# Filler transposes on the tensor engine in the mixture-of-experts phase, with the loop helper and waits they use

A Trainium2 kernel in raw Bass, reviewed for correctness before it was run.

## The reference

~~~python
import math
import jax, jax.numpy as jnp
from jax import lax
import numpy as np
D_MODEL = 1024
BATCH = 1
SEQ = 512
DEPTH = 2
DEC_BATCH = 8
DEC_SEQ = 4
PAST_LEN = 1024
PAGE_SIZE = 128
N_ATTN_LAYERS = (DEPTH + 1) // 2
N_CONV_LAYERS = DEPTH // 2
A_WIDTH = D_MODEL // 2
HD_A = 64
H_A = A_WIDTH // (2 * HD_A)
DK_A = 2 * HD_A
DV_A = 2 * HD_A
B_WIDTH = D_MODEL - A_WIDTH
CONV_B_WIDTH = 31
C_WIDTH = D_MODEL
CONV_C_WIDTH = 3
IN_EVEN = 3 * A_WIDTH + 2 * B_WIDTH
N_GROUPS = 4
EXPERTS_PER_GROUP = 8
N_EXPERTS = N_GROUPS * EXPERTS_PER_GROUP
TOP_K_IN_GROUP = 2
F_EXPERT = 512
MOE_BLOCK = 128
Q_BLOCK = 128
ALIBI_MAX = 8.0
EPS = 1e-6
NEG_BIG = -1e30
kernel_name = 'hybrid_diffattn_conformer_shortconv_hmoe_step'
def rmsnorm(x, g):
    x32 = x.astype(jnp.float32)
    y = x32 * lax.rsqrt(jnp.mean(x32 * x32, axis=-1, keepdims=True) + EPS)
    return (y * g.astype(jnp.float32)).astype(x.dtype)
def layernorm(x, g, b):
    x32 = x.astype(jnp.float32)
    mu = jnp.mean(x32, axis=-1, keepdims=True)
    xc = x32 - mu
    y = xc * lax.rsqrt(jnp.mean(xc * xc, axis=-1, keepdims=True) + EPS)
    return (y * g.astype(jnp.float32) + b.astype(jnp.float32)).astype(x.dtype)
def causal_dwconv(u, buf, w):
    xp = jnp.concatenate([buf.astype(u.dtype), u], axis=1)
    y = lax.conv_general_dilated(xp, w.astype(u.dtype), window_strides=(1,), padding='VALID',
                                 dimension_numbers=('NWC', 'WIO', 'NWC'), feature_group_count=u.shape[-1])
    new_buf = xp[:, xp.shape[1] - (w.shape[0] - 1):]
    return y, new_buf
def ada_mod(c, w, b):
    return jnp.split(jax.nn.silu(c) @ w + b, 6, axis=-1)
def modulate(x, g, shift, scale):
    return rmsnorm(x, g) * (1 + scale[:, None, :]) + shift[:, None, :]
def diff_attn_core(q, k, v, q_pos, k_pos, lam):
    slopes = jnp.exp2(-ALIBI_MAX * jnp.arange(1, H_A + 1, dtype=jnp.float32) / H_A)
    dist = (q_pos[:, None] - k_pos[None, :]).astype(jnp.float32)
    bias = -slopes[:, None, None] * jnp.abs(dist)
    causal = dist >= 0
    scale = HD_A ** -0.5
    def attn_map(qa, ka):
        s = jnp.einsum('bqhd,bkhd->bhqk', qa, ka).astype(jnp.float32) * scale + bias
        return jax.nn.softmax(jnp.where(causal, s, NEG_BIG), axis=-1)
    p = attn_map(q[..., :HD_A], k[..., :HD_A]) - lam * attn_map(q[..., HD_A:], k[..., HD_A:])
    return jnp.einsum('bhqk,bkhd->bqhd', p.astype(v.dtype), v)
def even_mixer(h, k_past, v_past, conv_buf, w_in, q_gain, k_gain, lam_q1, lam_k1, lam_q2, lam_k2,
               lam_init, sub_gain, cb_w, cb_b, cb_ln_g, cb_ln_b, w_out):
    bn, t, _ = h.shape
    proj = h @ w_in
    q, k, v, ga, gb = jnp.split(proj, [A_WIDTH, 2 * A_WIDTH, 3 * A_WIDTH, 3 * A_WIDTH + B_WIDTH], axis=-1)
    q = rmsnorm(q.reshape(bn, t, H_A, 2, HD_A), q_gain).reshape(bn, t, H_A, DK_A)
    k = rmsnorm(k.reshape(bn, t, H_A, 2, HD_A), k_gain).reshape(bn, t, H_A, DK_A)
    v = v.reshape(bn, t, H_A, DV_A)
    lam = (jnp.exp(jnp.sum((lam_q1 * lam_k1).astype(jnp.float32)))
           - jnp.exp(jnp.sum((lam_q2 * lam_k2).astype(jnp.float32))) + lam_init)
    if k_past is None:
        pos = jnp.arange(t, dtype=jnp.int32)
        nb = t // Q_BLOCK
        qb = jnp.moveaxis(q.reshape(bn, nb, Q_BLOCK, H_A, DK_A), 1, 0)
        pb = pos.reshape(nb, Q_BLOCK)
        ob = lax.map(lambda a: diff_attn_core(a[0], k, v, a[1], pos, lam), (qb, pb))
        o = jnp.moveaxis(ob, 0, 1).reshape(bn, t, H_A, DV_A)
    else:
        past = k_past.shape[1]
        k_all = jnp.concatenate([k_past.astype(k.dtype), k], axis=1)
        v_all = jnp.concatenate([v_past.astype(v.dtype), v], axis=1)
        k_pos = jnp.arange(past + t, dtype=jnp.int32)
        q_pos = past + jnp.arange(t, dtype=jnp.int32)
        o = diff_attn_core(q, k_all, v_all, q_pos, k_pos, lam)
    o = (rmsnorm(o, sub_gain) * (1.0 - lam_init)).reshape(bn, t, A_WIDTH)
    u = ga * jax.nn.sigmoid(gb)
    cv, new_buf = causal_dwconv(u, conv_buf, cb_w)
    cv = jax.nn.silu(layernorm(cv + cb_b, cb_ln_g, cb_ln_b))
    out = jnp.concatenate([o, cv], axis=-1) @ w_out
    return out, k, v, new_buf
def odd_mixer(h, conv_buf, w_in, conv_w, w_out):
    bg, cg, hx = jnp.split(h @ w_in, 3, axis=-1)
    y, new_buf = causal_dwconv(cg * hx, conv_buf, conv_w)
    return (bg * y) @ w_out, new_buf
def hier_moe(x, w_group, b_group, w_router, b_router, w_gate_up, w_down):
    bn, t, d = x.shape
    xf = x.reshape(-1, d)
    n = xf.shape[0]
    g_logits = (xf @ w_group).astype(jnp.float32) + b_group
    g_idx = jnp.argmax(g_logits, axis=-1)
    g_w = jnp.take_along_axis(jax.nn.softmax(g_logits, axis=-1), g_idx[:, None], axis=-1)
    e_logits = ((xf @ w_router).astype(jnp.float32) + b_router).reshape(n, N_GROUPS, EXPERTS_PER_GROUP)
    e_in_group = jnp.take_along_axis(e_logits, g_idx[:, None, None], axis=1)[:, 0]
    top_v, top_i = lax.top_k(e_in_group, TOP_K_IN_GROUP)
    weights = g_w * jax.nn.softmax(top_v, axis=-1)
    expert = (g_idx[:, None] * EXPERTS_PER_GROUP + top_i).reshape(-1).astype(jnp.int32)
    nk = n * TOP_K_IN_GROUP
    order = jnp.argsort(expert)
    e_sorted = expert[order]
    tok_sorted = order // TOP_K_IN_GROUP
    w_sorted = weights.reshape(-1)[order]
    sizes = jnp.bincount(expert, length=N_EXPERTS).astype(jnp.int32)
    padded = ((sizes + MOE_BLOCK - 1) // MOE_BLOCK) * MOE_BLOCK
    pad_end = jnp.cumsum(padded)
    pad_start = pad_end - padded
    start = jnp.cumsum(sizes) - sizes
    dest = pad_start[e_sorted] + jnp.arange(nk, dtype=jnp.int32) - start[e_sorted]
    n_blocks = (nk + MOE_BLOCK - 1) // MOE_BLOCK + N_EXPERTS
    xp = jnp.zeros((n_blocks * MOE_BLOCK, d), x.dtype).at[dest].set(xf[tok_sorted])
    block_e = jnp.minimum(jnp.searchsorted(pad_end, jnp.arange(n_blocks, dtype=jnp.int32) * MOE_BLOCK, side='right'),
                          N_EXPERTS - 1)
    def expert_block(a):
        xb, e = a
        gate, up = jnp.split(xb @ w_gate_up[e], 2, axis=-1)
        return (jax.nn.silu(gate) * up) @ w_down[e]
    yp = lax.map(expert_block, (xp.reshape(n_blocks, MOE_BLOCK, d), block_e)).reshape(-1, d)
    y = jax.ops.segment_sum(yp[dest] * w_sorted[:, None].astype(x.dtype), tok_sorted, num_segments=n)
    return y.reshape(bn, t, d)
def setup_inputs(seed: int = 0) -> dict:
    key = jax.random.key(seed)
    ks = iter(jax.random.split(key, 40))
    f32 = jnp.float32
    def nrm(shape, scale):
        return jax.random.normal(next(ks), shape, f32) * scale
    def gain(shape):
        return 1.0 + nrm(shape, 0.05)
    n_pages = PAST_LEN // PAGE_SIZE
    n_pool = (DEC_BATCH * n_pages * 5) // 4
    d = D_MODEL
    inp = {}
    inp['x_prompt'] = nrm((BATCH, SEQ, d), 1.0)
    inp['x_sample'] = nrm((DEC_BATCH, DEC_SEQ, d), 1.0)
    inp['cache_k'] = nrm((N_ATTN_LAYERS, n_pool, PAGE_SIZE, H_A, DK_A), 1.0)
    inp['cache_v'] = nrm((N_ATTN_LAYERS, n_pool, PAGE_SIZE, H_A, DV_A), 1.0)
    inp['state_conv_b'] = nrm((N_ATTN_LAYERS, DEC_BATCH, CONV_B_WIDTH - 1, B_WIDTH), 0.5)
    inp['state_conv_c'] = nrm((N_CONV_LAYERS, DEC_BATCH, CONV_C_WIDTH - 1, C_WIDTH), 0.5)
    inp['page_table'] = jax.random.permutation(next(ks), n_pool)[: DEC_BATCH * n_pages].reshape(
        DEC_BATCH, n_pages).astype(jnp.int32)
    inp['c_prompt'] = nrm((BATCH, d), 1.0)
    inp['c_sample'] = nrm((DEC_BATCH, d), 1.0)
    inp['norm_mix_g'] = gain((DEPTH, d))
    inp['norm_ffn_g'] = gain((DEPTH, d))
    inp['w_ada'] = nrm((DEPTH, d, 6 * d), 0.02)
    inp['b_ada'] = nrm((DEPTH, 6 * d), 0.01)
    inp['w_in_a'] = nrm((N_ATTN_LAYERS, d, IN_EVEN), d ** -0.5)
    inp['q_norm_g'] = gain((N_ATTN_LAYERS, 2, HD_A))
    inp['k_norm_g'] = gain((N_ATTN_LAYERS, 2, HD_A))
    inp['lam_q1'] = nrm((N_ATTN_LAYERS, HD_A), 0.1)
    inp['lam_k1'] = nrm((N_ATTN_LAYERS, HD_A), 0.1)
    inp['lam_q2'] = nrm((N_ATTN_LAYERS, HD_A), 0.1)
    inp['lam_k2'] = nrm((N_ATTN_LAYERS, HD_A), 0.1)
    inp['subln_g'] = gain((N_ATTN_LAYERS, DV_A))
    inp['convb_w'] = nrm((N_ATTN_LAYERS, CONV_B_WIDTH, 1, B_WIDTH), CONV_B_WIDTH ** -0.5)
    inp['convb_b'] = nrm((N_ATTN_LAYERS, B_WIDTH), 0.01)
    inp['convb_ln_g'] = gain((N_ATTN_LAYERS, B_WIDTH))
    inp['convb_ln_b'] = nrm((N_ATTN_LAYERS, B_WIDTH), 0.01)
    inp['w_out_a'] = nrm((N_ATTN_LAYERS, A_WIDTH + B_WIDTH, d), (A_WIDTH + B_WIDTH) ** -0.5)
    inp['w_in_c'] = nrm((N_CONV_LAYERS, d, 3 * C_WIDTH), d ** -0.5)
    inp['convc_w'] = nrm((N_CONV_LAYERS, CONV_C_WIDTH, 1, C_WIDTH), CONV_C_WIDTH ** -0.5)
    inp['w_out_c'] = nrm((N_CONV_LAYERS, C_WIDTH, d), C_WIDTH ** -0.5)
    inp['w_group'] = nrm((DEPTH, d, N_GROUPS), d ** -0.5)
    inp['b_group'] = nrm((DEPTH, N_GROUPS), 0.01)
    inp['w_router'] = nrm((DEPTH, d, N_EXPERTS), d ** -0.5)
    inp['b_router'] = nrm((DEPTH, N_EXPERTS), 0.01)
    inp['w_gate_up'] = nrm((DEPTH, N_EXPERTS, d, 2 * F_EXPERT), d ** -0.5)
    inp['w_down'] = nrm((DEPTH, N_EXPERTS, F_EXPERT, d), F_EXPERT ** -0.5)
    return inp
def reference(x_prompt, x_sample, cache_k, cache_v, state_conv_b, state_conv_c, page_table, c_prompt, c_sample,
              norm_mix_g, norm_ffn_g, w_ada, b_ada, w_in_a, q_norm_g, k_norm_g, lam_q1, lam_k1, lam_q2, lam_k2,
              subln_g, convb_w, convb_b, convb_ln_g, convb_ln_b, w_out_a, w_in_c, convc_w, w_out_c,
              w_group, b_group, w_router, b_router, w_gate_up, w_down):
    xp, xs = x_prompt, x_sample
    bp, bs = xp.shape[0], xs.shape[0]
    k_p, v_p, k_s, v_s, cb_p, cb_s, cc_p, cc_s = [], [], [], [], [], [], [], []
    for l in range(DEPTH):
        sh1p, sc1p, g1p, sh2p, sc2p, g2p = ada_mod(c_prompt, w_ada[l], b_ada[l])
        sh1s, sc1s, g1s, sh2s, sc2s, g2s = ada_mod(c_sample, w_ada[l], b_ada[l])
        hp = modulate(xp, norm_mix_g[l], sh1p, sc1p)
        hs = modulate(xs, norm_mix_g[l], sh1s, sc1s)
        i = l // 2
        if l % 2 == 0:
            lam_init = 0.8 - 0.6 * math.exp(-0.3 * l)
            prm = (w_in_a[i], q_norm_g[i], k_norm_g[i], lam_q1[i], lam_k1[i], lam_q2[i], lam_k2[i], lam_init,
                   subln_g[i], convb_w[i], convb_b[i], convb_ln_g[i], convb_ln_b[i], w_out_a[i])
            zero_buf = jnp.zeros((bp, CONV_B_WIDTH - 1, B_WIDTH), xp.dtype)
            op, kp_new, vp_new, bufp = even_mixer(hp, None, None, zero_buf, *prm)
            k_past = cache_k[i][page_table].reshape(bs, -1, H_A, DK_A)
            v_past = cache_v[i][page_table].reshape(bs, -1, H_A, DV_A)
            os_, ks_new, vs_new, bufs = even_mixer(hs, k_past, v_past, state_conv_b[i], *prm)
            k_p.append(kp_new)
            v_p.append(vp_new)
            k_s.append(ks_new)
            v_s.append(vs_new)
            cb_p.append(bufp)
            cb_s.append(bufs)
        else:
            zero_buf = jnp.zeros((bp, CONV_C_WIDTH - 1, C_WIDTH), xp.dtype)
            op, bufp = odd_mixer(hp, zero_buf, w_in_c[i], convc_w[i], w_out_c[i])
            os_, bufs = odd_mixer(hs, state_conv_c[i], w_in_c[i], convc_w[i], w_out_c[i])
            cc_p.append(bufp)
            cc_s.append(bufs)
        xp = xp + g1p[:, None, :] * op
        xs = xs + g1s[:, None, :] * os_
        hp = modulate(xp, norm_ffn_g[l], sh2p, sc2p)
        hs = modulate(xs, norm_ffn_g[l], sh2s, sc2s)
        moe_prm = (w_group[l], b_group[l], w_router[l], b_router[l], w_gate_up[l], w_down[l])
        xp = xp + g2p[:, None, :] * hier_moe(hp, *moe_prm)
        xs = xs + g2s[:, None, :] * hier_moe(hs, *moe_prm)
    return (xp, xs, jnp.stack(k_p), jnp.stack(v_p), jnp.stack(k_s), jnp.stack(v_s),
            jnp.stack(cb_p), jnp.stack(cb_s), jnp.stack(cc_p), jnp.stack(cc_s))
_drawn_inputs = setup_inputs
def setup_inputs(seed=0):
    import zlib
    import numpy as np
    out = dict(_drawn_inputs(seed))
    spreads = {}
    factors = {'q_norm_g': 3.147,
     'subln_g': 2.814,
     'convb_b': 8.0,
     'convb_ln_b': 25.515,
     'b_group': 24.671,
     'b_router': 14.873,
     'convb_ln_g': 3.912}
    for name, (base, spread) in spreads.items():
        noise = np.random.default_rng([zlib.crc32(name.encode()), seed]).standard_normal(out[name].shape)
        drawn = base * np.exp(spread * noise) if base else spread * noise
        out[name] = __import__('jax').numpy.asarray(drawn.astype(out[name].dtype))
    for name, factor in factors.items():
        out[name] = (out[name] * factor).astype(out[name].dtype)
    return out
~~~

## The kernel before

This version passed the check below.

Parts that the change does not touch are left out, as marked.

~~~python
from contextlib import ExitStack
import numpy as np
import concourse.bass as bass
from concourse import mybir
F32 = mybir.dt.float32
I32 = mybir.dt.int32
ALU = mybir.AluOpType
ACT = mybir.ActivationFunctionType
AX = mybir.AxisListType.X
P = 128
D = 1024
KD = D // P
TP, NSEQ, TS = 512, 8, 4
NS = NSEQ * TS
T = TP + NS
NT = TP // P + 1
LS = NT - 1
H, HD = 4, 64
PAST, PAGE = 1024, 128
NPG = PAST // PAGE
BW = 31
PAD = BW - 1
E, G, EG = 32, 4, 8
FE = 512
CAP = 64
XC = 32
NB = 1 + 16
assert CAP + XC * (NB - 1) >= T
PAIRS = E // 2
XTRA = 2 * (2 * T // XC)
XR = -(-(E * CAP + (XTRA + NB - 1) * XC) // P) * P
BIG = 1e30
EPS = 1e-6
LAM_INIT = 0.2
NR = E + G
MODS = 6
SLOT = 4096
NSLOT = 6
# ... lines 39 to 60 left out
def slot_numbers():
    return np.tile(np.arange(NB * CAP, dtype=np.float32), (P, 1))
# ... lines 63 to 80 left out
W_PRM, W_C, W_LAM = 0, 512, 1536
W_U, W_US, W_CV, W_V, W_RAW, W_SG = 0, 2168, 3256, 5432, 7992, 9528
W_N = W_SG + T
W_PT, W_E = W_RAW, W_CV
W_QB, W_S, W_KT, W_PS, W_OS, W_CM = 1216, 2240, 3296, 7992, 8568, 9592
W_RN = W_US
W_VP, W_CG, W_Y3, W_VS, W_VK, W_VN, W_ST = 0, 514, 1602, 2146, 2530, 2546, 3072
W_AP, W_BP, W_AS, W_BS = 4096, 5120, 6144, 7168
# ... lines 89 to 91 left out
W_XG, W_XT, W_HH, W_HT, W_Y = 0, 2048, 4096, 4608, 5120
W_XG2, W_XT2, W_HH2, W_HT2, W_Y2, W_G2 = 6144, 7168, 7680, 7936, 8192, 8704
W_ROW = 2048
W_AR = W_US + 512
W_G, W_YB, W_SC, W_GS = 0, 1024, 2048, 8192
W_RA, W_RB = 9760, 8448
assert W_RA + KD * NS <= W_N and W_RB + KD * NS <= W_G2 and R_EX + 6 * 48 <= W_BP and W_G2 + D <= W_RA
def hybrid_step(nc, a, o):
    with ExitStack() as ctx:
        def sb(name, shape, dt=F32):
            return ctx.enter_context(nc.sbuf_tensor(name, shape, dt))
        def sem(name):
            return ctx.enter_context(nc.semaphore(name))
        ring = sb("ring", [P, NSLOT, SLOT])
        X = sb("X", [P, NT, D])
        Hb = sb("Hb", [P, NT, D])
        hT = sb("hT", [P, KD, T])
        W = sb("W", [P, W_N])
        C = sb("C", [P, NC])
# ... lines 111 to 124 left out
        ps = ctx.enter_context(nc.psum_tensor("ps", [P, 8, 512], F32))
        x_dram = nc.dram_tensor("x_rows", (XR, D), F32).ap()
        ident, ones, upper = C[:, C_ID:C_ID + P], C[:, C_ONE:C_ONE + P], C[:, C_UP:C_UP + P]
        epsc = C[:, C_EPS:C_EPS + 1]
        bT = prm[:, 0:96]
# ... lines 130 to 149 left out
        QT = hflat[:, 0:H * T].rearrange("p (h t) -> p h t", h=H)
        KT = hflat[:, H * T:2 * H * T].rearrange("p (h t) -> p h t", h=H)
# ... lines 152 to 162 left out
        def whole(i):
            return out_units.index((1, i)) + 1
        def h_row(l, i):
            if l and i < LS:
                return ring[:, 4, D * i:D * i + D]
            return Hb[0:P if i < LS else NS, i, :]
        def y_pair(i, k):
            at = 2 * i + k
            r = P if i < LS else NS
            if i < 2:
                return hflat[0:r, D * at:D * at + D]
            if i < LS:
                return W[0:r, D * (at - 4):D * (at - 4) + D]
            return tflat[0:r, D * (1 + k):D * (2 + k)]
        def store_rows(eng, at, y, done_sem, parts=2):
            r, n = P // parts, D // parts
            for z in range(parts):
                eng.dma_start(x_dram[at, n * z:n * z + n], y[r * z:r * z + r, :]).then_inc(done_sem, 16)
        SMP_U, SMP_QKV, SMP_WO, SMP_IN = 0, 2, (5, 13), 7
        smp_rows = (W[0:P, W_RB:W_RB + 512], W[0:P, W_RB + 512:W_RB + 1024], sq)
        smp_rows_wo = (W[0:P, W_GS + D:W_GS + D + 512], W[0:P, 3072:3584])
        smp_done = [W[0:P, at:at + 4 * 3 * NS].rearrange("p (q s t) -> p q s t", q=4, s=3) for at in (W_RB + 1024, W_RB)]
        def rows(i):
            return P if i < LS else NS
        def toks(i):
            return slice(P * i, P * i + rows(i))
        def mod(l, m):
            return modT[:, MODS * KD * l + KD * m:MODS * KD * l + KD * m + KD, :]
        slot_in = [sem(f"slot_in{s}") for s in range(NSLOT)]
        v_in = [sem(f"v_in{j}") for j in range(2)]
        phase_end = sem("phase_end")
        S = {n: sem(n) for n in (
            "params_in x_in page_in c_tr c_ev smp_mm smp_ok ada_mm row_ok row_tr prm_tr lam_sum lam_exp ada_ev "
            "u_mm u_sig u_ok u_state st_tr st_ev conv un_ok uo_tr uo_ev "
            "tok_mm tok_copy tok_sq tok_ss tok_root tok_n tok_g tok_tr tok_ev kv_out "
            "bias_in at_s at_b at_m at_e at_p at_tr at_pt at_o at_ov "
            "sp_q sp_kt sp_eva sp_evd sp_s sp_new sp_d sp_exp sp_pt sp_ptev sp_ov sp_oev sp_ot sp_h "
            "on_sq on_mm on_root on_ok ln_mm ln_x ln_sq ln_root ln_n out_dma "
            "bch_mm cg_ok z_ok vs_in vs_tr vs_ok vo_tr vo_ok dve carried rows_set pad_set c_in misc_in route_in").split()}
        per_layer = dict(rms1_sum=NT, rms1_root=1, rms1_inv=1, rms2_sum=NT, rms2_root=NT, xn_a=2, xn_d=3, tr1=KD + 1,
                         ev1a=4, ev1d=5, gate_mm=1, gate_ev=4, wo_mm=2 * NT, wo_mul=2 * NT, wo_add=2 * NT, bc_mm=1,
                         bc_ev=8, rep_ok=4, h_ok=NT, disp=32 * NT, tr2=2 * LS + 1, ev2a=2 * LS + 1, lg_mm=1,
                         r_dif=1, r_exp=1, r_ok=1, cnt_mm=1, idx_ok=1, bounds=1, gate2_mm=1,
                         gate2_ev=4, y_w1=NT, y_add=NT)
        L = {n: sem(n) for n in per_layer}
        def layer_wait(eng, l, name, n):
            eng.wait_ge(L[name], per_layer[name] * l + n)
        M = {n: sem("m_" + n) for n in "xt_mm xa_ok xd_ok g0_mm gu_mm silu_ok h_ok ht_mm ht_ok down_mm y_ok".split()}
        x_in, y_out = ([sem(f"{n}{j}") for j in range(2)] for n in ("x_rows_in", "y_rows_out"))
        y_in = [sem(f"y_pair_in{i}") for i in range(NT)]
        F = {n: sem("f_" + n) for n in "gathered products act dve stored".split()}
        AHEAD = 2
        steps = [(c, k) for c in range(4) for k in range(BW + 1)]
        WITH_U, WITH_QK = 18, 8
        def conv_done(c, k):
            return steps.index((c, k)) + 1
        order_v = (0, 1, 2, 3, 4, 6, 7, 5)
        seq = 16 * NPG
        in0 = [16 + 5 * seq] * 2 + [112, 112, 128, 112]
        ADA, ADA0 = 4 * NSLOT, 4
        def ada_slot(n):
            return 2 + n if n < ADA0 else (5, 2, 3, 4)[n % 4]
        def ada_in(n):
            return 16 if n < ADA0 else 16 * (n // 4 + 1 + (n % 4 > 0))
        in1 = [in0[s] + 16 * PAIRS + (32 if s < 2 else 16) for s in range(NSLOT)]
        base_in = [in0, in1]
        def linker(eng, name):
            n = [0]
            def link(ins):
                n[0] += 1
                ins.then_inc(S[name], 1)
                eng.wait_ge(S[name], n[0])
            return link
        def meet(eng, k):
            eng.drain().then_inc(phase_end, 1)
            eng.wait_ge(phase_end, 4 * (k + 1))
        def done(l, n):
            return n + (E * l + AHEAD + 1)
        def pdone(l, p):
            return p + (PAIRS * l + AHEAD + 1)
        def further(eng, l, e, one_pass, ways=(4, 4)):
            passes = eng.value_load(tab[l][0:1, 0, bass.ds(e, 1)], min_val=1, max_val=NB)
            def some(ways, first, before):
                with eng.Fori(0, ways[0]) as i:
                    at = first + i * int(np.prod(ways[1:]))
                    with eng.If(passes > at):
                        if len(ways) == 1:
                            one_pass(before + at)
                        else:
                            some(ways[1:], at, before)
                    eng.nop()
            with eng.If(passes > 1):
                before = eng.value_load(tab[l][0:1, 1, bass.ds(e, 1)], min_val=0, max_val=XTRA - 1)
                some(ways, 1, before)
                eng.nop()
            eng.nop()
        def each_expert(eng, step):
            def quad(q, last=False):
                step(4 * q, 0, 2 * q, 0)
                step(4 * q + 1, 1, 2 * q, 0, nxt=(1, q, 2 * q + 1))
                step(4 * q + 2, 0, 2 * q + 1, 1)
                step(4 * q + 3, 1, 2 * q + 1, 1, nxt=None if last else (0, q + 1, 2 * q + 2))
            with eng.Fori(0, E // 4 - 1) as q:
                quad(q)
            quad(E // 4 - 1, last=True)
        def carry(eng):
            eng.sem_inc(S["carried"], 1)
        block = ctx.enter_context(nc.Block())
        @block.sync
        def _(sp):
            def load(s, src):
                sp.dma_start(ring[:, s, :].rearrange("p (k n) -> p k n", k=KD), src).then_inc(slot_in[s], 16)
            ada = a["w_ada"].rearrange("l (k p) n -> l p k n", p=P)
            def ada_load(n):
                l, b = divmod(n, ADA // 2)
                load(ada_slot(n), ada[l, :, :, 512 * b:512 * b + 512])
            for n in range(ADA0):
                ada_load(n)
            wina = a["w_in_a"][0].rearrange("(k p) n -> p k n", p=P)
            for s, col in enumerate((3, 4, 0, 1, 2)):
                if s >= 2:
                    sp.wait_ge(S["ada_mm"], s - 1)
                load(s, wina[:, :, 512 * col:512 * col + 512])
            sp.wait_ge(S["ada_mm"], ADA0)
            ada_load(ADA0)
            wouta = a["w_out_a"][0].rearrange("(k p) n -> p k n", p=P)
            for l in range(2):
                for dst, src in ((rb[:, l, 0:G], a["b_group"][l:l + 1, :].to_broadcast([P, G])),
                                 (rb[:, l, G:NR], a["b_router"][l:l + 1, :].to_broadcast([P, E])),
                                 (wr[:, l, :, 0:G], a["w_group"][l].rearrange("(k p) n -> p k n", p=P)),
                                 (wr[:, l, :, G:NR], a["w_router"][l].rearrange("(k p) n -> p k n", p=P))):
                    sp.dma_start(dst, src).then_inc(S["route_in"], 16)
            sp.wait_ge(S["page_in"], 16)
            ck = a["cache_k"][0].rearrange("n r h d -> n r (h d)")
            cvd = a["cache_v"][0].rearrange("n r h d -> n r (h d)")
            def cache(s, n, src):
                for g in range(NPG):
                    page = sp.value_load(pgt[0:1, n * NPG + g:n * NPG + g + 1], min_val=0, max_val=a["cache_k"].shape[1] - 1)
                    sp.dma_start(ring[:, s, 512 * g:512 * g + 512], src[page, :, :]).then_inc(slot_in[s], 16)
            sp.wait_ge(S["u_mm"], 4)
            cache(0, 0, ck)
            cache(1, 1, ck)
            for n in range(ADA0 + 1, ADA):
                if n < ADA0 + 4:
                    sp.wait_ge(S["tok_mm"], NT * (n - ADA0))
                else:
                    sp.wait_ge(S["ada_mm"], n - 3)
                ada_load(n)
            sp.wait_ge(S["ada_mm"], ADA - 3)
            load(5, wouta[:, :, 0:512])
            sp.wait_ge(S["ada_mm"], ADA)
            load(4, wouta[:, :, 512:1024])
            for n in range(2, NSEQ):
                sp.wait_ge(S["sp_kt"], 8 * (n - 1))
                cache(n % 2, n, ck)
            for n in (6, 7):
                sp.wait_ge(S["sp_kt"], 8 * (n + 1))
                cache(n % 2, n, cvd)
            def experts(l):
                gu = a["w_gate_up"][l].rearrange("e (p k) n -> e p k n", p=P)
                dn = a["w_down"][l].rearrange("e (k p) n -> e p k n", p=P)
                def part(e, j, k):
                    src = gu[e, :, 4 * k:4 * k + 4, :] if k < 2 else dn[e, :, :, :]
                    sp.dma_start(ring[:, 3 * j + k, :].rearrange("p (k n) -> p k n", k=4), src).then_inc(
                        slot_in[3 * j + k], 16)
                for s in range(NSLOT):
                    if l and s == 4:
                        continue
                    if l == 0 and s < 4:
                        sp.wait_ge(S["sp_ov"], (6, 7, 5, 8)[s])
                    elif l == 0:
# ... lines 334 to 339 left out
                def rows_in(p, j):
                    sp.wait_ge(M["xt_mm"], pdone(l, p - 2))
                    sp.dma_start(xg[:, j, :], x_dram[bass.ds(P * p, P), :]).then_inc(x_in[j], 16)
                def step(n, j, e, pair=None):
# ... lines 344 to 346 left out
                    part(e, j, 1)
                    if pair is not None:
                        rows_in(*pair)
                    sp.wait_ge(M["down_mm"], done(l, n))
# ... lines 351 to 385 left out
        def _(pe):
            mm, tr = nc.tensor.matmul, nc.tensor.transpose
            def tile8(s):
                return ring[:, s, :].rearrange("p (k n) -> p k n", k=KD)
# ... lines 390 to 394 left out
            for c in range(KD):
                x = tr(ps[:, 7, 9 * c:9 * c + 9], W[0:9, W_C + P * c:W_C + P * c + P], ident[0:9, 0:9])
            x.then_inc(S["c_tr"], 1)
            pe.wait_ge(S["c_ev"], 2)
# ... lines 399 to 411 left out
            for n in range(ADA0):
# ... lines 413 to 415 left out
                if n == 0:
                    pe.wait_ge(S["params_in"], 16 * 9)
                    tr(ps[:, 6, 0:96], W[0:96, 0:P], ident[0:96, 0:96])
                    tr(ps[:, 6, 96:165], W[0:69, P:2 * P], ident[0:69, 0:69])
                    tr(ps[:, 6, 165:289], W[0:124, 2 * P:3 * P], ident[0:124, 0:124]).then_inc(S["prm_tr"], 1)
                    continue
                if n >= 3:
# ... lines 423 to 438 left out
            def norm_transposes(l):
                layer_wait(pe, l, "xn_a", 2)
                layer_wait(pe, l, "xn_d", 3)
                for c in range(KD):
                    if c >= 4:
                        layer_wait(pe, l, "ev1a" if c % 2 == 0 else "ev1d", (c - 4) // 2 + 1)
                    for i in range(4):
                        x = tr(ps[:, c % 4, P * i:P * i + P], Hb[:, i, P * c:P * c + P], ident)
                    x.then_inc(L["tr1"], 1)
                for c in range(KD):
                    x = tr(ps[:, 4, NS * c:NS * c + NS], Hb[0:NS, LS, P * c:P * c + P], ident[0:NS, 0:NS])
                x.then_inc(L["tr1"], 1)
                layer_wait(pe, l, "ev1a", 4)
                layer_wait(pe, l, "ev1d", 5)
            def spread(l, n, src, b0, at=W_RA):
                for c in range(KD):
                    mm(ps[:, b0 + c // 4, P * (c % 4):P * (c % 4) + P], src[:, c, 0:1].to_broadcast([P, P]), ident,
                       start=True, stop=True)
                layer_wait(pe, l, "rep_ok", n)
                for c in range(KD):
                    x = mm(ps[0:NS, b0 + 2 + c // 4, P * (c % 4):P * (c % 4) + P], w(at, KD, NS)[:, c, :], ident,
                           start=True, stop=True)
                return x
# ... lines 462 to 464 left out
            def out_proj(l, yT, slots, arrived):
# ... lines 466 to 483 left out
                def h_turns(j):
                    i = norm_turn[j]
                    layer_wait(pe, l, "h_ok", j + 1)
                    if i == LS:
                        for c in range(KD):
                            x = tr(ps[:, 4, NS * c:NS * c + NS], h_row(l, LS)[:, P * c:P * c + P], ident[0:NS, 0:NS])
                        x.then_inc(L["tr2"], 1)
                        return
# ... lines 492 to 494 left out
                    for c in range(KD):
                        x = tr(ps[:, 6 + c // 4, P * (c % 4):P * (c % 4) + P], h_row(l, i)[:, P * c:P * c + P], ident)
                        if c % 4 == 3:
                            x.then_inc(L["tr2"], 1)
# ... lines 499 to 548 left out
            for r in range(2):
                for c in range(4):
                    x = tr(ps[:, 6 + r, 120 * c:120 * c + 120], w(W_RAW + 512 * r, 4, P, rows=120)[:, c, :],
                           ident[0:120, 0:120])
            x.then_inc(S["st_tr"], 1)
            pe.wait_ge(S["st_ev"], 2)
            pe.wait_ge(S["u_ok"], 8)
            for u in range(3 * NT):
# ... lines 557 to 570 left out
                if 0 <= v < 2 * NT:
# ... lines 572 to 575 left out
                    for c in range(H):
                        x = tr(ps[:, 6 + v % 2, P * c:P * c + r], raw[0:r, v % 3, P * c:P * c + P], ident[0:r, 0:r])
                    x.then_inc(S["tok_tr"], 1)
            meet(pe, 1)
# ... lines 580 to 585 left out
            for c in range(4):
                tr(ps[0:PAD, 6, P * c:P * c + P], uT[:, c, TP:TP + PAD], ident)
            for c in range(4):
                x = tr(ps[0:NS, 4, P * c:P * c + P], w(W_SG, 4, NS)[:, c, :], ident)
            x.then_inc(S["uo_tr"], 1)
            ada_product(4, 7)
# ... lines 592 to 616 left out
            for u in range(4 * H):
# ... lines 618 to 625 left out
                for c in range(i + 1):
                    x = tr(ps[:, 4 + u % 2, P * c:P * c + P], w(W_E, 4, 4, P)[:, 2 * (u % 2), c, :], ident)
                x.then_inc(S["at_tr"], 1)
                row_turns(u + 7, 7, W_AR)
# ... lines 630 to 644 left out
            QB = w(W_QB, NSEQ, H, 32)
            kt = w(W_KT, 2 * H, 512)
            pT = w(W_PS, NPG + 1, 64)
            def key_turns(n, q):
# ... lines 649 to 653 left out
                for g in range(4):
                    at = 512 * (4 * (q // 4) + g) + P * (q % 4)
                    x = tr(ps[:, 4 + q % 2, P * g:P * g + P], ring[:, n % 2, at:at + P], ident)
                x.then_inc(S["sp_kt"], 1)
            def scores(n, half):
# ... lines 659 to 677 left out
            def keys(n, held=None):
                key_turns(n, 0)
                key_turns(n, 1)
                if held is not None:
                    scores(held, 1)
                for q in range(2, 6):
# ... lines 684 to 720 left out
                    pe.wait_ge(S["sp_ptev"], 4)
                at = 16 * (order_v[i] % 2)
                for h in range(H):
                    x = mm(ps[:, 3, TS * h:TS * h + TS],
                           w(W_OS, 2, 512)[:, i % 2, P * h:P * h + P],
                           C[:, C_SUM + at + TS * h:C_SUM + at + TS * h + TS], start=True, stop=True)
                x.then_inc(S["sp_ot"], 1)
            for n in range(4):
                keys(n, n - 1 if n else None)
            key_turns(4, 0)
            key_turns(4, 1)
            scores(3, 1)
            new_scores(0)
            for q in range(2, 6):
                key_turns(4, q)
            scores(4, 0)
            key_turns(4, 6)
            key_turns(4, 7)
            weights(0)
            scores(4, 1)
            values(0)
            for n in range(5, NSEQ):
                keys(n)
                if n < NSEQ - 1:
                    values(n - 4)
                    scores(n, 1)
                else:
                    scores(n, 1)
                    new_scores(1)
                    values(n - 4)
                gather(n - 5)
            weights(1)
            for i in range(4, NSEQ):
                values(i)
                gather(i - 1)
            gather(NSEQ - 1)
            meet(pe, 4)
            pe.wait_ge(S["on_sq"], H + 1)
            mm(ps[:, 4, 0:H * NS], ones, sq[:, 0:H * NS], start=True, stop=True).then_inc(S["on_mm"], 1)
            pe.wait_ge(S["on_root"], H + 1)
            h_spreads(0)
            layer_wait(pe, 0, "bc_ev", 4)
            spread(0, 3, mod(0, 2), 0).then_inc(L["gate_mm"], 1)
            meet(pe, 5)
            layer_wait(pe, 0, "gate_ev", 4)
            out_proj(0, hT, (5, 4), (in0[5], in0[4]))
            def ffn(l, k0):
                layer_wait(pe, l, "wo_mul", 2 * NT)
                layer_wait(pe, l, "r_ok", 1)
                mm(ps[:, 6, 0:E * NT + E], ones, w(R_CUM, E * NT + E), start=True, stop=False, skip_group_check=True)
                mm(ps[:, 6, 0:E * NT], upper, w(R_CC, E * NT), start=False, stop=True, skip_group_check=True).then_inc(
                    L["cnt_mm"], 1)
                spread(l, 4, mod(l, 5), 0).then_inc(L["gate2_mm"], 1)
                meet(pe, k0)
                def gate_up(xt, j, half, signal):
                    for k in range(4 * half, 4 * half + 4):
                        at = ring[:, 3 * j + half, D * (k % 4):D * (k % 4) + D].rearrange("p (g f) -> p g f", g=2)
                        for z in range(2):
                            x = mm(ps[CAP * z:CAP * z + CAP, 2 + j, :], xt[:, k, :], at[:, :, 256 * z:256 * z + 256],
                                   start=(k == 0), stop=(k == KD - 1))
                    x.then_inc(signal, 1)
                def h_turns(src, j, signal):
                    for k in range(2):
                        x = tr(ps[:, 4 + 3 * j, P * k:P * k + P], src[:, P * k:P * k + P], ident)
                    x.then_inc(signal, 1)
                def down(ht, j, signal):
                    for k in range(FE // P):
                        for z in range(2):
                            at = D * k + 512 * z
                            x = mm(ps[CAP * z:CAP * z + CAP, 5 + j, :], ht[:, k % 2, CAP * (k // 2):CAP * (k // 2) + CAP],
                                   ring[:, 3 * j + 2, at:at + 512], start=(k == 0), stop=(k == FE // P - 1))
                    x.then_inc(signal, 1)
                def pair_turns(lane, count, p):
                    pe.wait_ge(x_in[lane], count * 16 + (16 * (PAIRS // 2) * l + 16))
                    pe.wait_ge(M["xa_ok"], pdone(l, p - 1))
                    pe.wait_ge(M["xd_ok"], pdone(l, p - 1))
                    carry(pe)
                    for k in range(KD):
                        x = tr(ps[:, k // 4, P * (k % 4):P * (k % 4) + P], xg[:, lane, k:D:KD], ident)
                    x.then_inc(M["xt_mm"], 1)
                def landed(j, k, p):
                    pe.wait_ge(slot_in[3 * j + k], p * 16 + (base_in[l][3 * j + k] + 16))
                def step(n, j, p, lane, nxt=None):
                    def one_pass(c):
                        pe.wait_ge(F["gathered"], c * 16)
                        pe.wait_ge(M["xa_ok"], pdone(l, p))
                        carry(pe)
                        for k in range(KD):
                            x = tr(ps[:, 0, XC * k:XC * k + XC], xg2[:, k:D:KD], ident[0:XC, 0:XC])
                        x.then_inc(F["products"], 1)
                        pe.wait_ge(F["dve"], c * 4 - 3)
                        pe.wait_ge(M["h_ok"], done(l, n - 2))
                        for half in range(2):
                            landed(j, half, p)
                            carry(pe)
                            for k in range(4 * half, 4 * half + 4):
                                at = ring[:, 3 * j + half, D * (k % 4):D * (k % 4) + D].rearrange("p (g f) -> p g f", g=2)
                                for z in range(4):
                                    x = mm(ps[XC * z:XC * z + XC, 2 + j, 0:256], xT2[:, k, :], at[:, :, P * z:P * z + P],
                                           start=(k == 0), stop=(k == KD - 1))
                        x.then_inc(F["products"], 1)
                        pe.wait_ge(F["dve"], c * 4 - 2)
                        pe.wait_ge(M["ht_ok"], done(l, n - 2))
                        tr(ps[:, 4 + 3 * j, 0:P], hh2, ident).then_inc(F["products"], 1)
                        pe.wait_ge(F["dve"], c * 4 - 1)
                        pe.wait_ge(M["y_ok"], done(l, n - 2))
                        landed(j, 2, p)
                        for k in range(4):
                            for z in range(4):
                                at = D * k + 256 * z
                                x = mm(ps[XC * z:XC * z + XC, 5 + j, 0:256], hhT2[:, k, :],
                                       ring[:, 3 * j + 2, at:at + 256], start=(k == 0), stop=(k == 3))
                        x.then_inc(F["products"], 1)
                    further(pe, l, n, one_pass, ways=(2, 2, 2, 2))
                    pe.wait_ge(M["xa_ok"], pdone(l, p))
                    pe.wait_ge(M["xd_ok"], pdone(l, p))
                    pe.wait_ge(M["h_ok"], done(l, n - 2))
                    xt = xT[:, lane, :, CAP * j:CAP * j + CAP]
                    landed(j, 0, p)
                    carry(pe)
                    gate_up(xt, j, 0, M["g0_mm"])
                    landed(j, 1, p)
                    carry(pe)
                    gate_up(xt, j, 1, M["gu_mm"])
                    if nxt is not None:
                        pair_turns(*nxt)
                    pe.wait_ge(M["h_ok"], done(l, n))
                    pe.wait_ge(M["ht_ok"], done(l, n - 2))
                    carry(pe)
                    h_turns(hh[:, j, :], j, M["ht_mm"])
                    landed(j, 2, p)
                    pe.wait_ge(M["ht_ok"], done(l, n))
                    pe.wait_ge(M["y_ok"], done(l, n - 2))
                    carry(pe)
                    down(hhT[:, j], j, M["down_mm"])
                pair_turns(0, 0, 0)
                each_expert(pe, step)
            ffn(0, 6)
            for n in ("h_ok", "ht_ok", "y_ok"):
                pe.wait_ge(M[n], done(0, E - 1))
            h_spreads(1)
            layer_wait(pe, 1, "bc_ev", 8)
            for j, i in enumerate(in_turn):
                pe.wait_ge(L["xn_d"], per_layer["xn_d"] + j + 1)
                if i == LS:
                    for c in range(KD):
                        x = tr(ps[:, 7, NS * c:NS * c + NS], Hb[0:NS, LS, P * c:P * c + P], ident[0:NS, 0:NS])
                    x.then_inc(L["tr1"], 1)
                    continue
                for c in range(KD):
                    if (i, c) == (0, KD - 1):
                        layer_wait(pe, 1, "ev1d", 1)
                    x = tr(ps[:, c, P * i:P * i + P], Hb[:, i, P * c:P * c + P], ident)
                    if i == LS - 1:
                        x.then_inc(L["tr1"], 1)
            layer_wait(pe, 1, "ev1a", 4)
            layer_wait(pe, 1, "ev1d", 5)
            pe.wait_ge(S["vs_in"], 16)
            for c in range(KD):
                x = tr(ps[:, 7, 16 * c:16 * c + 16], w(W_ST, D, rows=16)[:, P * c:P * c + P], ident[0:16, 0:16])
            x.then_inc(S["vs_tr"], 1)
            pe.wait_ge(S["vs_ok"], 1)
            for c in range(KD):
                if c >= 2:
                    pe.wait_ge(S["z_ok"], c - 1)
                for s in range(3):
                    r = 3 * (c // 4) + s
                    if c % 4 == 0:
                        pe.wait_ge(slot_in[r], in0[r] + 16 * PAIRS + 16)
                        if s:
                            pe.wait_ge(S["smp_ok"], SMP_IN + r)
                        sample_strips(3, hT, r)
                    ws = tile8(r)[:, :, P * (c % 4):P * (c % 4) + P]
                    for k in range(KD):
                        x = mm(ps[:, 4 * (c % 2) + s, :], ws[:, k, :], hT[:, k, 0:TP], start=(k == 0), stop=(k == KD - 1))
                if c % 4 == 0:
                    pe.wait_ge(S["smp_ok"], SMP_IN + 3 * (c // 4) + 3)
                    for q in range(4):
                        for s in range(3):
                            at = 3 * NS * q + NS * s
                            x = strip_turn(ps[:, 7 if c < 4 else 3, at:at + NS], smp_rows[s], q)
                x.then_inc(S["bch_mm"], 1)
            meet(pe, 7)
            for c in range(KD):
                tr(ps[0:2, c // 4, P * (c % 4):P * (c % 4) + P], vK[:, c, :], ident)
            for c in range(KD):
                x = tr(ps[0:NS, 2 + c // 4, P * (c % 4):P * (c % 4) + P], vN[:, c, :], ident)
            x.then_inc(S["vo_tr"], 1)
            spread(1, 3, mod(1, 2), 4).then_inc(L["gate_mm"], 1)
            pe.wait_ge(S["vo_ok"], 4)
            out_proj(1, zT, (0, 1), (in1[0], in1[1]))
            ffn(1, 8)
        @block.scalar
        def _(act):
            fn = nc.scalar.activation
            def copy(out, src, **k):
                return fn(out, src, ACT.Copy, **k)
            def ld(dst, src, name="params_in"):
                act.dma_start(dst, src).then_inc(S[name], 16)
            for n in ("xa_ok", "silu_ok", "y_ok"):
                act.sem_inc(M[n], AHEAD)
            for j in range(2):
                act.sem_inc(y_out[j], 32)
            act.sem_inc(F["stored"], 64)
            ld(W[0:1, W_C:W_C + D], a["c_prompt"], "c_in")
            ld(W[1:9, W_C:W_C + D], a["c_sample"], "c_in")
            ld(C[:, :], a["consts"], "c_in")
            act.dma_start(X[:, 0:4, :], a["x_prompt"][0].rearrange("(i p) d -> p i d", p=P)).then_inc(S["x_in"], 16)
            act.dma_start(X[0:NS, LS, :], a["x_sample"].rearrange("s t d -> (s t) d")).then_inc(S["x_in"], 16)
            ld(W[0:96, 0:P], a["b_ada"].rearrange("l (m p) -> (l m) p", p=P))
            at = 0
# ... lines 932 to 1148 left out
            def ffn(l, k0):
# ... lines 1150 to 1183 left out
                def pair_turned(lane, count, p):
                    act.wait_ge(M["xt_mm"], pdone(l, p))
                    act.wait_ge(M["gu_mm"], done(l, 2 * p - 3))
                    carry(act)
                    copy(flat(xT[:, lane, 0:4, :]), ps[:, 0, :]).then_inc(M["xa_ok"], 1)
                def step(n, j, p, lane, nxt=None):
                    def one_pass(c):
                        act.wait_ge(F["products"], c * 4 + 2)
                        carry(act)
# ... lines 1193 to 1195 left out
                        store_rows(act, bass.ds(c * XC + (E * CAP - XC), XC), yh2, F["stored"], 4)
                    further(act, l, n, one_pass)
                    fn(st[0:1, 91:92], st[0:1, 90:91], ACT.Silu)
                    act.wait_ge(M["gu_mm"], done(l, n))
                    act.wait_ge(M["ht_mm"], done(l, n - 2))
                    carry(act)
                    fn(hh[:, j, :], ps[:, 2 + j, 0:256], ACT.Silu).then_inc(M["silu_ok"], 1)
                    if nxt is not None:
                        pair_turned(*nxt)
                    act.wait_ge(M["down_mm"], done(l, n))
                    act.wait_ge(y_out[j], p * 32 + (32 * PAIRS * l + 32))
# ... lines 1207 to 1269 left out
        def _(dve):
# ... lines 1271 to 1273 left out
            def b3(x, n):
                return x.unsqueeze(len(x.shape)).to_broadcast(list(x.shape) + [n])
            for n in ("xd_ok", "h_ok", "ht_ok"):
                dve.sem_inc(M[n], AHEAD)
            v.memset(st[:, :], 1.0).then_inc(S["pad_set"], 1)
# ... lines 1279 to 1526 left out
            def ffn(l, k0):
# ... lines 1528 to 1601 left out
                def pair_turned(lane, count, p):
                    dve.wait_ge(M["xt_mm"], pdone(l, p))
                    dve.wait_ge(M["gu_mm"], done(l, 2 * p - 3))
                    carry(dve)
                    v.tensor_copy(flat(xT[:, lane, 4:8, :]), ps[:, 1, :]).then_inc(M["xd_ok"], 1)
                def step(n, j, p, lane, nxt=None):
                    def one_pass(c):
                        dve.wait_ge(F["products"], c * 4 + 1)
                        carry(dve)
# ... lines 1611 to 1619 left out
                        v.tensor_copy(yh2, ps[:, 5 + j, 0:256]).then_inc(F["dve"], 1)
                    further(dve, l, n, one_pass)
                    dve.wait_ge(M["silu_ok"], done(l, n))
                    tt(hh[:, j, :], hh[:, j, :], ps[:, 2 + j, 256:512], ALU.mult).then_inc(M["h_ok"], 1)
                    if nxt is not None:
                        pair_turned(*nxt)
                    dve.wait_ge(M["ht_mm"], done(l, n))
                    dve.wait_ge(M["down_mm"], done(l, n - 2))
# ... lines 1628 to 1690 left out
        def _(pool):
# ... lines 1692 to 1738 left out
            def ffn(l, k0):
# ... lines 1740 to 1748 left out
                meet(pool, k0)
                def step(n, j, p, lane, nxt=None):
                    def one_pass(c):
                        pool.wait_ge(F["products"], c * 4 - 3)
                        carry(pool)
                        pool.dma_start(xg2, x_dram[bass.ds(c * XC + (E * CAP - XC), XC), :]).then_inc(F["gathered"], 16)
                    further(pool, l, n, one_pass)
                each_expert(pool, step)
                for j in range(2):
# ... lines 1758 to 1771 left out
_INS = ["x_prompt", "x_sample", "cache_k", "cache_v", "state_conv_b", "state_conv_c", "page_table", "c_prompt",
# ... lines 1773 to 1775 left out
_OUTS = [("y_prompt", (1, TP, D)), ("y_sample", (NSEQ, TS, D)), ("k_prompt", (1, 1, TP, H, P)),
# ... lines 1777 to 1779 left out
def kernel(**inputs):
# ... lines 1781 to 1786 left out
    for name, x in given.items():
        x = np.ascontiguousarray(x)
        arrays[f"in_{name}_dram"] = x
        a[name] = nc.dram_tensor(f"in_{name}_dram", x.shape, mybir.dt.from_np(x.dtype), kind="ExternalInput").ap()
    o = {name: nc.dram_tensor(f"out_{name}_dram", shape, F32, kind="ExternalOutput").ap() for name, shape in _OUTS}
# ... lines 1792 to 1795 left out
~~~

## The change

The tensor engine idles in the expert loop while it waits for the other engines to evacuate PSUM, and its clock drops in those gaps. The change issues throw-away 128×128 transposes of the identity into a PSUM bank that is free at those moments, so that the array stays busy. They go between the stages of an extra pass, after each nested group of extra passes through a new `between` hook of `further`, and in those steps that do not turn the next pair's rows. One added wait on `xd_ok` makes sure the bank has been emptied before the first filler writes it.

~~~diff
--- before.py
+++ after.py
@@ -239,9 +239,9 @@
         def done(l, n):
             return n + (E * l + AHEAD + 1)
         def pdone(l, p):
             return p + (PAIRS * l + AHEAD + 1)
-        def further(eng, l, e, one_pass, ways=(4, 4)):
+        def further(eng, l, e, one_pass, ways=(4, 4), between=None):
             passes = eng.value_load(tab[l][0:1, 0, bass.ds(e, 1)], min_val=1, max_val=NB)
             def some(ways, first, before):
                 with eng.Fori(0, ways[0]) as i:
                     at = first + i * int(np.prod(ways[1:]))
@@ -249,8 +249,10 @@
                         if len(ways) == 1:
                             one_pass(before + at)
                         else:
                             some(ways[1:], at, before)
+                            if between is not None:
+                                between()
                     eng.nop()
             with eng.If(passes > 1):
                 before = eng.value_load(tab[l][0:1, 1, bass.ds(e, 1)], min_val=0, max_val=XTRA - 1)
                 some(ways, 1, before)
@@ -797,18 +799,23 @@
                     carry(pe)
                     for k in range(KD):
                         x = tr(ps[:, k // 4, P * (k % 4):P * (k % 4) + P], xg[:, lane, k:D:KD], ident)
                     x.then_inc(M["xt_mm"], 1)
+                def fill(n):
+                    for _ in range(n):
+                        tr(ps[:, 1, 0:P], ident, ident)
                 def landed(j, k, p):
                     pe.wait_ge(slot_in[3 * j + k], p * 16 + (base_in[l][3 * j + k] + 16))
                 def step(n, j, p, lane, nxt=None):
                     def one_pass(c):
                         pe.wait_ge(F["gathered"], c * 16)
                         pe.wait_ge(M["xa_ok"], pdone(l, p))
+                        pe.wait_ge(M["xd_ok"], pdone(l, p))
                         carry(pe)
                         for k in range(KD):
                             x = tr(ps[:, 0, XC * k:XC * k + XC], xg2[:, k:D:KD], ident[0:XC, 0:XC])
                         x.then_inc(F["products"], 1)
+                        fill(4)
                         pe.wait_ge(F["dve"], c * 4 - 3)
                         pe.wait_ge(M["h_ok"], done(l, n - 2))
                         for half in range(2):
                             landed(j, half, p)
@@ -818,8 +825,9 @@
                                 for z in range(4):
                                     x = mm(ps[XC * z:XC * z + XC, 2 + j, 0:256], xT2[:, k, :], at[:, :, P * z:P * z + P],
                                            start=(k == 0), stop=(k == KD - 1))
                         x.then_inc(F["products"], 1)
+                        fill(5)
                         pe.wait_ge(F["dve"], c * 4 - 2)
                         pe.wait_ge(M["ht_ok"], done(l, n - 2))
                         tr(ps[:, 4 + 3 * j, 0:P], hh2, ident).then_inc(F["products"], 1)
                         pe.wait_ge(F["dve"], c * 4 - 1)
@@ -830,9 +838,10 @@
                                 at = D * k + 256 * z
                                 x = mm(ps[XC * z:XC * z + XC, 5 + j, 0:256], hhT2[:, k, :],
                                        ring[:, 3 * j + 2, at:at + 256], start=(k == 0), stop=(k == 3))
                         x.then_inc(F["products"], 1)
-                    further(pe, l, n, one_pass, ways=(2, 2, 2, 2))
+                        fill(3)
+                    further(pe, l, n, one_pass, ways=(2, 2, 2, 2), between=lambda: fill(3))
                     pe.wait_ge(M["xa_ok"], pdone(l, p))
                     pe.wait_ge(M["xd_ok"], pdone(l, p))
                     pe.wait_ge(M["h_ok"], done(l, n - 2))
                     xt = xT[:, lane, :, CAP * j:CAP * j + CAP]
@@ -843,12 +852,16 @@
                     carry(pe)
                     gate_up(xt, j, 1, M["gu_mm"])
                     if nxt is not None:
                         pair_turns(*nxt)
+                    else:
+                        fill(6)
                     pe.wait_ge(M["h_ok"], done(l, n))
                     pe.wait_ge(M["ht_ok"], done(l, n - 2))
                     carry(pe)
                     h_turns(hh[:, j, :], j, M["ht_mm"])
+                    if nxt is None:
+                        fill(3)
                     landed(j, 2, p)
                     pe.wait_ge(M["ht_ok"], done(l, n))
                     pe.wait_ge(M["y_ok"], done(l, n - 2))
                     carry(pe)
~~~

## The check

The check is the build for the chip, then a run in the instruction-level simulator with its race detector on. The run must end, and the outputs must be finite and agree with the reference within bounds. The ways it can end:

A. it passes
B. a data race: two accesses to the same memory (SBUF, PSUM or DRAM) that nothing orders, a PSUM bank conflict among them
C. a semaphore race: a wait that different increments can meet, or an increment or clear that is not ordered with a wait and can change what the wait sees
D. deadlock or hang: instructions wait on each other for ever, whether the build finds the cycle, the simulator stops, or the run times out
E. NaN or inf turns up in an output or on the way
F. wrong values: finite, but they differ from the reference by more than the check allows
G. a read of memory that was never written or still holds another tile's data, or an access out of bounds
H. the build refuses the kernel: no space, an operand or instruction that the hardware rules do not allow, or a check of the builder such as low-precision accumulation
I. the chip stops the program with an error

## The review, before the run

**PSUM bank 1, the highest risk.** Every filler is `tr(ps[:, 1, 0:P], ident, ident)`. In the expert phase bank 1 is otherwise written only by `pair_turns` (k = 4..7, `ps[:, k // 4, ...]`). Its only reader shown is the Vector copy `v.tensor_copy(flat(xT[:, lane, 4:8, :]), ps[:, 1, :]).then_inc(M["xd_ok"], 1)`. The PSUM page of the Trainium skill says a PE write and a Vector read of one bank and quadrant collide even at disjoint columns. Each filler must therefore follow the copy of the latest pair turned.

- **Extra passes.** When step n with pair p enters `further`, the latest `pair_turns` is p, issued by the previous odd step or before the loop. `one_pass` now waits `xd_ok` for `pdone(l, p)` ahead of `fill(4)`, `fill(5)` and `fill(3)`. The old `xa_ok` wait covered only bank 0, so the new wait is needed, and it is there.
- **`between`.** It runs inside `If(passes > at)` after the inner `some`. The inner first trip tests the same `at`, so at least one `one_pass`, with its wait, has run first.
- **`fill(6)` and the later `fill(3)`.** They are emitted only when `nxt` is None: steps 4q, 4q+2 and the very last. Each such step has already waited `xd_ok` for `pdone(l, p)` before `gate_up`, and no newer pair is turned in it.
- **Odd steps with `nxt`.** Pair p+1 goes into bank 1 and the Vector engine may still be reading it. Neither filler is emitted there. The next filler lies in the following step, whose `p` is that new pair, behind its own wait.

**Counts.** `xd_ok` starts at AHEAD = 2. Pair 0 of layer 0 raises it to 3, and `pdone(0, 0)` is 3. Pair 0 of layer 1 raises it to 19, and `pdone(1, 0)` is 16 + 3 = 19. No filler increments a semaphore, so the four `F["products"]` per pass and the `c * 4 - 3` style waits are unchanged.

**Deadlock from the new wait.** The Vector engine runs `pair_turned(p)` in step n-1 or earlier, before it enters `further` for this pair. That copy needs `xt_mm` of pair p and `gu_mm` of expert 2p-3, both issued earlier by the PE. Nothing in the pass feeds it, so no cycle forms.

**Data read after a filler.** The next `pair_turns` rewrites all of bank 1 after the fillers on the same engine. The tensor engine page states that matmuls start and end in program order, so `xt_mm` on the last turn also covers the fillers. No live accumulation group sits in bank 1: gate/up uses 2 and 3, h turns 4 and 7, down 5 and 6. Clearing its written-bits harms nothing.

**Phase edges.** Fillers begin after `meet(pe, k0)` and after the first pair's copy. After the last expert, later users of bank 1 must follow new PE writes, which are in order behind the fillers.

**Operands and build.** `ident` lies in the constants tile and is finite; the output is [128, 128] fp32, 512 bytes within one bank. `between` defaults to None, so the ACT, Vector and Pool loops keep their shape. The extra wait repeats the expression `pdone(l, p)` already used by the line above it, so register pressure in the four-deep loop should barely move.

**Least trusted place:** the added `xd_ok` wait in `one_pass` together with `between`, because the whole change rests on bank 1 being empty there. The trace closes it.

A 91%, B 4%, C 1%, D 1%, E 0.5%, F 0.5%, G 0.5%, H 1%, I 0.5%.

Forecast: A

## The result

The version passed the check. It also gave the right result on a Trainium2 chip.

## Which parts matter

Each of these was run through the same check:

- the change without its part at lines 807 to 807 (from `carry(pe)`) of the kernel before: passed the check

## Why

Every added instruction on the tensor engine is either the filler `tr(ps[:, 1, 0:P], ident, ident)` or the extra `xd_ok` wait in `one_pass`. The version holds if bank 1 carries nothing live whenever a filler writes it. In the code shown for the expert loop, bank 1 has one other writer, `pair_turns` with k = 4 to 7. It has one reader, the Vector copy of `ps[:, 1, :]` that increments `xd_ok`.

**Fillers in a step without `nxt`.** `fill(6)` and the following `fill(3)` run only in steps 4q, 4q+2 and the last. Each such step has already passed the older line `pe.wait_ge(M["xd_ok"], pdone(l, p))` ahead of `gate_up`, and it turns no newer pair. Emitting these fillers in steps with `nxt` would have been a damaging slip. A filler writes columns 0 to 127 of bank 1, exactly where k = 4 of the new pair sits, so identity values could replace rows that Vector had not yet copied. That variant was not run.

**Fillers in an extra pass.** After the first `F["dve"]` wait of the pass, Vector has reached its own `one_pass`. In its program that lies behind the copy of pair p, so `fill(5)`, the closing `fill(3)` and `between` are ordered even without the new wait. `between` always follows at least one pass, because the first inner trip tests the same `at` as its parent.

**The first filler, `fill(4)`.** This one precedes any `F["dve"]` wait of its pass. The run without the added `xd_ok` wait, the part at line 807, also passed, so that wait did not decide this check. The printed code gives a reason for nearly every step:

- A step 4q+1 or 4q+3 uses the same pair as the step before it, which waited on `xd_ok` before `gate_up`.
- A step 4q+2, or a step 4q other than step 0, follows a step that turned its pair. In that earlier step the tensor engine waits `pe.wait_ge(M["ht_ok"], done(l, n))` before `down`. Vector calls `pair_turned(*nxt)` before `dve.wait_ge(M["ht_mm"], done(l, n))`. The `ht_ok` increment answering that turn falls in left-out lines, presumably right after, so the bank 1 copy comes earlier in Vector's order.

Step 0 of each layer is what remains. Pair 0 is turned before the loop, and no earlier `ht_ok` covers it. There the added wait is the only order shown between `fill(4)` and the copy, and it matters only if expert 0 needs an extra pass. The evidence does not say whether expert 0 did so in the checked inputs, or whether the pass without the wait rests on something else.

**Counts.** No filler increments a semaphore, so `F["products"]` still rises by four per pass. `xd_ok` starts at 2, reaches 18 after the 16 pairs of layer 0, and is 19 after pair 0 of layer 1, which equals `pdone(1, 0)`. Waiting on it forms no cycle in the code shown: the copy waits on `xt_mm` of its pair and an earlier `gu_mm`, both issued before that pass, and Vector's shown waits ahead of the copy do not need that pass.

**Overwritten fillers.** The next `pair_turns` writes all 512 columns of bank 1 on the same engine, after the fillers. No sum accumulates there: gate/up uses banks 2 and 3, the h turns 4 and 7, down 5 and 6.

No timing is shown, so whether the fillers speed the kernel up is not settled.

## On a chip

The version with the wait gave the right result on a Trainium2 chip, but the version without it is not shown to have been run there. The TensorE page of the Trainium skill says transposes do not count as busy for the clock gate the way matmuls do, so whether these fillers keep the clock up is open; no timing is shown.

## The review in hindsight

The forecast was right. The deciding step was placing every filler against the Vector copy of bank 1, and seeing that `fill(6)` and its companion are left out of steps with `nxt`.

One claim was too broad: "The old `xa_ok` wait covered only bank 0, so the new wait is needed, and it is there." The run without that wait passed. The review assumed that only `xd_ok` could order the copy before the filler. It did not follow `pe.wait_ge(M["ht_ok"], done(l, n))` in the preceding step against the place of `pair_turned(*nxt)` in Vector's program. If the left-out `ht_ok` increment follows Vector's `ht_mm` wait, that chain covers every pair except pair 0 of each layer, so the wait is the only visible order just for the first extra pass of expert 0.

## What to carry to other kernels

When throw-away work is added to a PSUM bank, list that bank's readers and other writers and find, at each insertion point, the latest write that a reader may not yet have read, including branches that turn the next tile early. Before calling a new wait necessary, follow the older waits on later instructions of the same in-order engine, since they may already give that order. Then check the first trip separately, because a chain through the previous trip does not exist there. A pass with a wait removed does not show that the wait is idle for inputs that take another branch.
